# A change to a kernel

A Trainium2 kernel in Tile. Each change is traced through the code before it is run; then its result is given, and at the end why.

## The inputs

From the reference program:

~~~python
D_MODEL = 2048
BATCH = 1
SEQ = 256
DEPTH = 2
N_A_LAYERS = DEPTH // 2
N_B_LAYERS = DEPTH - N_A_LAYERS
RWKV_HEAD_DIM = 64
RWKV_HEADS = D_MODEL // RWKV_HEAD_DIM
DECAY_LORA = max(32, int(round(1.8 * D_MODEL ** 0.5 / 32)) * 32)
AAA_LORA = max(32, int(round(1.8 * D_MODEL ** 0.5 / 32)) * 32)
GATE_LORA = max(32, int(round(0.6 * D_MODEL ** 0.8 / 32)) * 32)
N_MIX = 6
GN_EPS = 64e-5
L2_EPS = 1e-12
HEAD_DIM = 64
N_Q_HEADS = D_MODEL // HEAD_DIM
N_KV_HEADS = max(1, N_Q_HEADS // 8)
Q_PER_KV = N_Q_HEADS // N_KV_HEADS
WINDOW = 128
BLOCK = 128
ROPE_THETA = 10000.0
D_FF = 4 * D_MODEL
RMS_EPS = 1e-6
kernel_name = "yoco_rwkv7_swa_sink_hybrid"
_drawn_inputs = setup_inputs
def setup_inputs(seed: int = 0) -> dict:
    key = jax.random.key(seed)
    ks = list(jax.random.split(key, 40))
    f32 = jnp.float32
    nxt = lambda: ks.pop()
    nrm = lambda shape, scale: jax.random.normal(nxt(), shape, f32) * scale
    D, nA, nB = D_MODEL, N_A_LAYERS, N_B_LAYERS
    H, N = RWKV_HEADS, RWKV_HEAD_DIM
    return {
        "x": nrm((BATCH, SEQ, D), 1.0),
        "a_norm": 1.0 + nrm((nA, D), 0.02),
        "a_mix": jax.random.uniform(nxt(), (nA, N_MIX, D), f32),
        "a_w_rkv": nrm((nA, 3, D, D), D ** -0.5),
        "a_w0": jax.random.uniform(nxt(), (nA, D), f32, -6.0, 0.0),
        "a_w1": nrm((nA, D, DECAY_LORA), D ** -0.5),
        "a_w2": nrm((nA, DECAY_LORA, D), 0.1 * DECAY_LORA ** -0.5),
        "a_a0": nrm((nA, D), 0.5),
        "a_a1": nrm((nA, D, AAA_LORA), D ** -0.5),
        "a_a2": nrm((nA, AAA_LORA, D), 0.1 * AAA_LORA ** -0.5),
        "a_g1": nrm((nA, D, GATE_LORA), D ** -0.5),
        "a_g2": nrm((nA, GATE_LORA, D), GATE_LORA ** -0.5),
        "a_k_k": 0.85 + nrm((nA, D), 0.05),
        "a_k_a": 1.0 + nrm((nA, D), 0.05),
        "a_r_k": nrm((nA, H, N), 0.1),
        "a_ln_x_w": 1.0 + nrm((nA, D), 0.02),
        "a_ln_x_b": nrm((nA, D), 0.02),
        "a_w_out": nrm((nA, D, D), D ** -0.5),
        "mlp_norm": 1.0 + nrm((DEPTH, D), 0.02),
        "mlp_w_up": nrm((DEPTH, D, D_FF), D ** -0.5),
        "mlp_w_down": nrm((DEPTH, D_FF, D), D_FF ** -0.5),
        "kv_norm": 1.0 + nrm((D,), 0.02),
        "w_kv": nrm((D, 2 * N_KV_HEADS * HEAD_DIM), D ** -0.5),
        "k_norm": 1.0 + nrm((HEAD_DIM,), 0.02),
        "b_norm": 1.0 + nrm((nB, D), 0.02),
        "b_w_q": nrm((nB, D, N_Q_HEADS * HEAD_DIM), D ** -0.5),
        "b_q_norm": 1.0 + nrm((nB, HEAD_DIM), 0.02),
        "b_sinks": nrm((nB, N_Q_HEADS), 0.5),
        "b_w_o": nrm((nB, N_Q_HEADS * HEAD_DIM, D), (N_Q_HEADS * HEAD_DIM) ** -0.5),
    }
def setup_inputs(seed=0):
    import zlib
    import numpy as np
    out = dict(_drawn_inputs(seed))
    spreads = {}
    factors = {'a_norm': 2.826,
     'a_w1': 8.0,
     'a_w2': 8.0,
     'a_k_k': 2.78,
     'a_ln_x_w': 5.281,
     'a_ln_x_b': 5.145,
     'kv_norm': 8.0,
     'k_norm': 8.0,
     'b_norm': 8.0,
     'b_q_norm': 8.0,
     'b_sinks': 64.0}
    for name, (base, spread) in spreads.items():
        noise = np.random.default_rng([zlib.crc32(name.encode()), seed]).standard_normal(out[name].shape)
        drawn = base * np.exp(spread * noise) if base else spread * noise
        out[name] = __import__('jax').numpy.asarray(drawn.astype(out[name].dtype))
    for name, factor in factors.items():
        out[name] = (out[name] * factor).astype(out[name].dtype)
    return out
~~~

## The kernel

This version passes the check below. Parts that the changes do not touch are left out, as marked.

~~~python
import math
from collections import deque
from itertools import chain
from contextlib import ExitStack
import numpy as np
import concourse.bass as bass
import concourse.tile as tile
from concourse import mybir
F32 = mybir.dt.float32
F32R = mybir.dt.float32r
AF = mybir.ActivationFunctionType
ALU = mybir.AluOpType
AX = mybir.AxisListType
P = 128
T = 256
D = 2048
KT = D // P
NPAIR = 16
NCH = 4
FF = 8192
RMS_EPS = 1e-6
GN_EPS = 64e-5
EM = math.exp(-0.5)
NXA, NXB = 32, 16
F1 = (5.0, 0.7, 3.0, 2.5, 3.0)
FM = 1.4
FS = 1.3
SIDE = 0.6
LW = 17.0
LP = 4.5
M0 = 17
SUB = 12
PH, PR = 6, (5, 8)
PG = 4
PB = dict(acc=2, ps=2, mg=2, y=1, gn=1)
WB = dict(rv=3, bt=2, st=2, sv=2, ta=2, sq=2, ei=2, nr=2, mk=1)
VECS = ["a_norm", "mix0", "mix1", "mix2", "mix3", "mix4", "mix5", "w0", "a0", "k_k", "k_a", "r_k",
        "ln_w", "ln_b", "mlp_norm0", "kv_norm", "b_norm", "mlp_norm1"]
VI = {n: i for i, n in enumerate(VECS)}
def _consts():
    c = {}
    p = np.arange(P)
    c["ident"] = np.eye(P)
    c["hsel"] = p[:, None] // 64 == np.arange(2)[None, :]
    c["bones"] = (p[:, None] // 64 == p[None, :] // 64).astype(np.float32)
    s = p[:, None] % 64
    t = np.arange(64)[None, :]
    c["msc"] = np.concatenate([s <= t, s < t], axis=1)
    c["strict"] = s < t
    c["off16"] = (s // 32 == t // 32) & (s // 16 < t // 16)
    sm = np.ones((P, NCH, 65))
    sm[:, :, 0] = 0
    c["scan"] = sm.reshape(P, -1)
    return _pack(c)
def _consts2():
    c = {}
    i = np.arange(P)[:, None]
    j = np.arange(P)[None, :]
    neg = -1e30
    own = np.where(j <= i, 0.0, neg)
    prev = np.where(j > i, 0.0, neg)
    c["amask"] = np.concatenate([own, prev, own], axis=1)
    half = 32
    inv = np.power(np.float32(10000.0), -np.arange(half, dtype=np.float32) / np.float32(half)).astype(np.float32)
    ang = np.arange(T, dtype=np.float32)[:, None] * inv[None, :]
    for nm, f in (("cos", np.cos), ("sin", np.sin)):
        v = f(ang.astype(np.float64)).astype(np.float32).reshape(2, P, half).transpose(1, 0, 2)
        c[nm] = v.reshape(P, 64)
    return _pack(c)
def _pack(c):
    at, parts, off = {}, [], 0
    for k, v in c.items():
        v = np.asarray(v, np.float32)
        at[k] = (off, v.shape[1])
        off += v.shape[1]
        parts.append(v)
    return np.ascontiguousarray(np.concatenate(parts, axis=1)), at
CST, CAT = _consts()
CST2, CAT2 = _consts2()
S1W = 7 * T + 4
def s1_views(x):
    def c3(a, w=64):
        return x[:, a:a + NCH * w].rearrange("p (c t) -> p c t", c=NCH)
    bk = x[:, 2 * T:4 * T].rearrange("p (c a t) -> p c a t", c=NCH, a=2)
    return c3(0), c3(T), bk, x[:, 4 * T:5 * T], c3(5 * T, 65), c3(6 * T + 4)
class K:
    def __init__(self, tc, d, out, stop=None, dbg=None):
        self.tc, self.nc, self.d, self.out, self.stop, self.dbg = tc, tc.nc, d, out, stop, dbg or {}
    def c(self, name):
        o, w = CAT[name]
        return self.cst[:, o:o + w]
    def c2(self, name):
        o, w = CAT2[name]
        return self.cst2[:, o:o + w]
    def vec(self, name, kt):
        i = VI[name] * KT + kt
        return self.par[:, i:i + 1]
    def xlt(self, name, dt=F32R, tag="xa"):
        shape = [P, 2, T] if dt == F32R else [P, 512]
        return self.xl.tile(shape, dt, tag=tag, bufs=NXA if tag == "xa" else NXB, name=name)
    def t2(self, tag, name):
        return self.wk.tile([P, 512], F32, tag=tag, bufs=WB[tag], name=name)
    def ps(self, name, tag="ps"):
        return self.pp.tile([P, 512], F32, tag=tag, bufs=PB[tag], name=name)
    def acc(self, name):
        self.nacc += 1
        return self.ps(name, self.acc_tags[self.nacc % len(self.acc_tags)])
    def split(self, raw, q, name):
        return self.high_low(raw[q // 2][:, (q % 2) * 512:(q % 2 + 1) * 512], name)
    def high_low(self, src, name):
        nc = self.nc
        k, n = src.shape
        wh = self.wsp.tile([P, 512], F32R, tag="wh", name=f"wh_{name}")[:k, :n]
        wl = self.wsp.tile([P, 512], F32R, tag="wl", name=f"wl_{name}")[:k, :n]
        nc.scalar.activation(wh, src, AF.Copy)
        nc.vector.tensor_tensor(wl, src, wh.bitcast(F32), ALU.subtract)
        return wh, wl
    def load(self, src, name):
        raws = []
        for a in range(0, src.shape[1], 1024):
            b = min(a + 1024, src.shape[1])
            raw = self.wraw.tile([P, 1024], F32, tag="raw", name=f"raw_{name}_{a}")
            self.nc.sync.dma_start(raw[:, :b - a], src[:, a:b])
            raws.append(raw)
        return raws
    def gemm_c(self, src, xt, name):
        nc = self.nc
        raw = self.load(src.rearrange("p k c -> p (k c)"), name)
        ps = self.acc(f"ps_{name}")
# ... lines 130 to 143 left out
        pss = [self.acc(f"ps_{name}_{t}") for t in range(2)]
        nk = 4 * len(srcs)
        def part(t, kb, wh, wl):
            tt = slice(t * P, (t + 1) * P)
            nc.tensor.matmul(pss[t], xt[kb][:, 0, tt], wh, start=(kb == 0), stop=False)
            nc.tensor.matmul(pss[t], xt[kb][:, 1, tt], wh, start=False, stop=False)
            nc.tensor.matmul(pss[t], xt[kb][:, 0, tt], wl, start=False, stop=(kb == nk - 1))
# ... lines 151 to 164 left out
    def rsqrt(self, v, n, name):
        y = self.sm.tile([P, n], F32, tag=f"ry{n}", bufs=2, name=f"y_{name}")
        self.nc.gpsimd.tensor_tensor(y, v, self.mhalf[:, :n], ALU.pow)
        return y
    def rstd(self, h, name, vector=False):
        nc = self.nc
        ss = self.sm.tile([P, 2, 4], F32, tag="ss", name=f"ss_{name}")
        for n in range(4):
            for t in range(2):
# ... lines 174 to 176 left out
                else:
                    junk = self.sm.tile([P, 512], mybir.dt.bfloat16, tag="junk", name=f"junk_{name}{t}{n}")
# ... lines 179 to 183 left out
        v = self.sm.tile([P, 2], F32, tag="ssv", name=f"v_{name}")
# ... lines 185 to 187 left out
    def rstd_row(self, rs, name):
        nc = self.nc
        ps = self.ps(f"rb_{name}")
        for t in range(2):
            dg = self.sm.tile([P, P], F32, tag="dg", name=f"dg_{name}{t}")
            nc.vector.tensor_scalar(dg, self.c("ident"), rs[:, t:t + 1], None, ALU.mult)
            nc.tensor.matmul(ps[:, t * P:(t + 1) * P], self.ones, dg, start=True, stop=True)
        rb = self.sm.tile([P, T], F32, tag="rb", name=f"rbs_{name}")
        nc.scalar.activation(rb, ps[:, :T], AF.Copy)
        return rb
    def xT(self, h, gains, name, tags, banks=("ps",)):
        res = [[] for _ in gains]
        for g in range(KT // 2):
            self.xT_part(g, h, gains, name, tags, banks, res)
        return res
    def xT_part(self, g, h, gains, name, tags, banks, res):
        nc = self.nc
        ps = self.ps(f"xT_{name}{g}", banks[g % len(banks)])
# ... lines 206 to 219 left out
    def run(self):
        tc, nc, d = self.tc, self.nc, self.d
        with ExitStack() as es:
            self.cp = es.enter_context(tc.tile_pool(name="cp", bufs=1))
            self.xl = es.enter_context(tc.tile_pool(name="xl", bufs=1))
            self.wraw = es.enter_context(tc.tile_pool(name="wraw", bufs=4))
            self.wsp = es.enter_context(tc.tile_pool(name="wsp", bufs=3))
            self.cst = self.cp.tile([P, CST.shape[1]], F32, name="cst")
            self.par = self.cp.tile([P, len(VECS) * KT], F32, name="par")
            self.ones = self.cp.tile([P, P], F32, name="ones")
# ... lines 230 to 233 left out
            self.mhalf = self.cp.tile([P, 8], F32, name="mhalf")
            h = None
            nc.vector.memset(self.mhalf, -0.5)
            self.pp = es.enter_context(tc.tile_pool(name="pp", bufs=1, space=bass.MemoryType.PSUM))
            self.nacc = 0
            for stop, accs, part in (("rwkv", ("acc",), self.rwkv_in_order),
# ... lines 240 to 243 left out
                with tc.tile_pool(name=f"sm{stop}", bufs=1) as self.sm:
# ... lines 245 to 248 left out
    def store(self, h):
        for t in range(2):
            for n in range(4):
                self.nc.sync.dma_start(self.out[t * P:(t + 1) * P, n * 512:(n + 1) * 512], h[t][n])
    def load_h(self, name, eng):
        h = [[None] * 4 for _ in range(2)]
        for n in range(4):
            for t in range(2):
                h[t][n] = self.xlt(f"{name}{t}{n}", F32)
                eng[t].dma_start(h[t][n], self.d["x"][t * P:(t + 1) * P, n * 512:(n + 1) * 512])
        return h
    def rwkv_in_order(self, h):
        with self.tc.manual_schedule(engines={mybir.EngineType.PE}):
            return self.rwkv()
# ... lines 263 to 276 left out
    def drain(self, gen):
        for _ in gen:
            pass
    def product(self, src, xt, name, done, bank="acc"):
        nc = self.nc
        src = src.rearrange("p k c -> p (k c)")
        ps = self.ps(f"ps_{name}", bank)
        for q in range(4):
            if q % 2 == 0:
                raw = self.load(src[:, 512 * q:512 * q + 1024], f"{name}_{q}")
            wh, wl = self.split(raw, q % 2, f"{name}_{q}")
            for j in range(4):
                kt = 4 * q + j
                nc.tensor.matmul(ps, wh[:, j * P:(j + 1) * P], xt[kt].rearrange("p a t -> p (a t)"),
                                 start=(kt == 0), stop=False, skip_group_check=True)
                nc.tensor.matmul(ps[:, :T], wl[:, j * P:(j + 1) * P], xt[kt][:, 0, :],
                                 start=False, stop=(kt == KT - 1), skip_group_check=True)
                if kt == KT - 1:
                    done(ps)
                yield 0.32
    def rwkv(self):
        tc, nc, d = self.tc, self.nc, self.d
        with ExitStack() as es:
            wk = es.enter_context(tc.tile_pool(name="wk", bufs=1))
            dr = es.enter_context(tc.tile_pool(name="dr", bufs=1, space=bass.MemoryType.DRAM))
# ... lines 302 to 304 left out
            self.sp = [dr.tile([2, P, S1W - T], F32, name=f"sp{c}") for c in range(NPAIR // 2)]
            self.za = [dr.tile([64, 32, 64], F32, name=f"za{i}") for i in range(2)]
            self.zx = [dr.tile([4, 32, 32, 64], F32, name=f"zx{i}") for i in range(2)]
            hv = self.cp.tile([P, 4 * KT], F32, name="hv")
            def pv(name):
                i = VI[name] * KT
                return self.par[:, i:i + KT]
# ... lines 312 to 316 left out
            self.bones = self.cp.tile([P, P], F32R, name="bones")
            nc.vector.tensor_copy(self.bones, self.c("bones"))
            x = self.load_h0
            rs = self.rstd(x, "x", True)
            gm = self.cp.tile([P, 2 * KT], F32, name="gm")
            nc.vector.tensor_tensor(gm[:, KT:], pv("a_norm"), pv("mix1"), ALU.mult)
            nc.vector.tensor_tensor(gm[:, :KT], pv("a_norm"), gm[:, KT:], ALU.subtract)
            dgs = []
            for t in range(2):
                dgs.append(self.sm.tile([P, P], F32, tag="dgx", bufs=2, name=f"dgx{t}"))
                nc.vector.tensor_scalar(dgs[t], self.c("ident"), rs[:, t:t + 1], None, ALU.mult)
            xn = [None] * KT
            xps = [None] * (KT // 2)
            def transposes(g):
                xps[g] = ps = self.ps(f"xT{g}", ("ps", "ps", "y", "gn")[g % 4])
                for jj in range(2):
                    kt = 2 * g + jj
                    for t in range(2):
                        nc.tensor.matmul(ps[:, jj * T + t * P:jj * T + (t + 1) * P],
                                         x[t][kt // 4][:, (kt % 4) * P:(kt % 4 + 1) * P], dgs[t], start=True, stop=True)
            for g in range(4):
                transposes(g)
            def lerp(i, kt, dst):
                nc.vector.scalar_tensor_tensor(dst, xn[kt][:, T:], self.vec(f"mix{i}", kt), xn[kt][:, :T],
                                               ALU.mult, ALU.add)
            def lerp_pool(i, kt, dst):
                nc.scalar.activation(dst, xn[kt][:, T:], AF.Copy, scale=self.vec(f"mix{i}", kt))
                nc.gpsimd.tensor_tensor(dst, dst, xn[kt][:, :T], ALU.add)
            def lerp_hl(i, nm, kt, f):
                lf = wk.tile([P, T], F32, tag="lf", bufs=3, name=f"lf{nm}{kt}")
                f(i, kt, lf)
                o = self.xlt(f"l{nm}{kt}")
                nc.scalar.activation(o[:, 0, :], lf, AF.Copy)
                nc.vector.tensor_tensor(o[:, 1, :], lf, o[:, 0, :].bitcast(F32), ALU.subtract)
                return o
            def key_done(s):
                ks = self.t2("rv", f"k_{s}").rearrange("p (j t) -> p j t", j=2)
                return ks, [lambda ps, j=j: self.join(ks[:, j], ps, f"k{2 * s + j}") for j in range(2)]
            xk = [None] * KT
            kss = {}
            first = []
            for s in range(2):
                kss[s], done = key_done(s)
                for j in range(2):
                    first.append(self.product(d["wrkv"][1, 2 * s + j], xk, f"k{2 * s + j}", done[j], ("acc", "mg")[s]))
            def lora1(i, wname, m, nm, bank, lf_, tags, lfs=None):
                per = 1024 // m // 4 * 4
                groups = [(a, min(a + P, m)) for a in range(0, m, P)]
                ps = self.ps(f"ps_{nm}", bank)
                pss = [ps[:, T * j:T * j + T] for j in range(len(groups))]
                lfs = {} if lfs is None else lfs
                for kt in range(KT):
                    if kt % per == 0:
                        raw = self.load(d[wname][:, kt:kt + per, :].rearrange("p k c -> p (k c)"), f"{nm}{kt}")[0]
                    for k in range(kt, min(kt + 4, KT)):
                        if k not in lfs:
                            lfs[k] = self.t2(tags[k % len(tags)], f"lf{nm}{k}")[:, :T]
                            lf_(i, k, lfs[k])
                    lf = lfs[kt]
                    o = (kt % per) * m
                    for (a, b), ps in zip(groups, pss):
                        nc.tensor.matmul(ps[:b - a], raw[:, o + a:o + b], lf, start=(kt == 0 and a == 0),
                                         stop=(kt == KT - 1), skip_group_check=True)
                    if kt == KT - 1:
                        lora_out[nm] = pss
                    yield 0.43 * len(groups)
            lora_out = {}
            self.hwa = [wk.tile([96, 2, T], F32R, name=f"hwa{i}") for i in range(2)]
            loras = (lora1(3, "w1", 96, "w1", "ps", lerp_pool, ("st", "bt")),
                     lora1(4, "a1", 96, "a1", "ps", lerp, ("sv", "mk")))
            def lora_block(n):
                for _ in range(n):
                    for gen in loras:
                        next(gen)
            def first_lerp(i, kt, dst):
                src = xps[kt // 2][:, (kt % 2) * T:(kt % 2 + 1) * T]
                nc.scalar.activation(dst, src, AF.Copy, scale=gm[:, kt:kt + 1])
                nc.vector.scalar_tensor_tensor(dst[:, 1:], src[:, :T - 1], gm[:, KT + kt:KT + kt + 1], dst[:, 1:],
                                               ALU.mult, ALU.add)
            for q in range(4):
                for kt in range(4 * q, 4 * q + 4):
# ... lines 398 to 400 left out
                    nc.scalar.activation(xn[kt][:, :T], src, AF.Copy, scale=self.vec("a_norm", kt))
                    nc.gpsimd.tensor_tensor(xn[kt][:, T + 1:], xn[kt][:, :T - 1], xn[kt][:, 1:T], ALU.subtract)
                    nc.gpsimd.tensor_scalar(xn[kt][:, T:T + 1], xn[kt][:, 0:1], -1.0, None, ALU.mult)
                if q < 2:
                    transposes(2 * q + 4)
                    transposes(2 * q + 5)
                if q == 3:
                    lora_block(8)
                for gen in first:
                    for j in range(4):
                        next(gen)
            for gen in first:
                self.drain(gen)
            lora_block(8)
            for gen in loras:
                self.drain(gen)
            hwa = self.pair2("sv", "hwa")[:96]
            nc.scalar.activation(hwa[:, 0], lora_out["w1"][0][:96], AF.Tanh)
            nc.scalar.activation(hwa[:, 1], lora_out["a1"][0][:96], AF.Copy)
            nc.scalar.activation(self.hwa[0], hwa, AF.Copy)
            nc.vector.tensor_tensor(self.hwa[1], hwa, self.hwa[0].bitcast(F32), ALU.subtract)
            lfg, gt = {}, {}
            def lerp_g(kt):
                if kt % 2 == 0:
                    gt[kt // 2] = self.xlt(f"lg{kt // 2}", F32)
                lfg[kt] = gt[kt // 2][:, kt % 2 * T:kt % 2 * T + T]
                lerp_pool(5, kt, lfg[kt])
            def g_lora():
                yield from lora1(5, "g1", 256, "g1", "acc", None, (), lfg)
                sg = self.pair2("rv", "sg")
                for j, gp in enumerate(lora_out["g1"]):
                    nc.scalar.activation(sg[:, j, :], gp, AF.Tanh, scale=0.5)
                nc.vector.tensor_scalar(sg, sg, 0.5, 0.5, ALU.mult, ALU.add)
                self.sg = [wk.tile([P, 2, T], F32R, name=f"sg{i}") for i in range(2)]
                nc.scalar.activation(self.sg[0], sg, AF.Copy)
                nc.vector.tensor_tensor(self.sg[1], sg, self.sg[0].bitcast(F32), ALU.subtract)
            def take(gen, n):
                for _ in range(n):
                    c = next(gen, None)
                    if c is None:
                        return
                    yield c
# ... lines 443 to 450 left out
            def rv_product(p, i):
                if p not in rvs:
                    rvs[p] = self.t2("rv", f"rv{p}")
                dst = rvs[p][:, :T] if i == 0 else rvs[p][:, T:]
                nm = ("r", "v")[i // 2]
                yield from self.product(d["wrkv"][i, p], (xr, xv)[i // 2], f"{nm}{p}",
                                        lambda ps: self.join(dst, ps, f"{nm}{p}"))
# ... lines 458 to 460 left out
            def step(i):
                if 4 * s + i >= M0:
                    next(merge)
            for s in range(8):
                if s < 6:
                    kss[s + 2], done = key_done(s + 2)
                    for j in range(2):
                        self.queue.append(self.product(d["wrkv"][1, 2 * s + 4 + j], xk, f"k{2 * s + 4 + j}", done[j]))
                else:
                    self.queue.append(rv_product(s - 6, 0))
                    self.queue.append(take(gl, (8, 9)[s - 6]))
                if s == 0:
                    for kt in range(KT):
                        self.side.append(lambda kt=kt: xr.__setitem__(kt, lerp_hl(0, "r", kt, lerp)))
                if s == 6:
                    for kt in range(KT):
                        self.side.append(lambda kt=kt: lerp_g(kt))
                    for kt in range(4):
                        self.side.popleft()()
                    for kt in range(KT):
                        self.side.append(lambda kt=kt: xv.__setitem__(kt, lerp_hl(2, "v", kt, lerp_pool)))
                ks = kss.pop(s)
                side2 = self.key_norm(2 * s, ks, side)
# ... lines 484 to 511 left out
            def products():
                while stream:
                    p, i = stream.popleft()
                    yield from rv_product(p, i)
                    if i == 2:
                        ready.add(p)
            def need(p):
                while p not in ready:
                    next(gp, None)
            gp = products()
            self.queue.append(gp)
            def merge_steps(n):
                for _ in range(n):
                    next(merge)
                    self.fill(FM)
# ... lines 527 to 535 left out
            def start(w):
                self.queue.append(take(w, 28))
                yield 0.0
# ... lines 539 to 558 left out
                def hopf():
                    hop[0] += 1
                    t = target
                    while extra and extra[0][0] <= hop[0]:
                        g = extra.popleft()[1]
                        t -= next(g, 0.0)
                    if t > 0:
                        self.fill(t)
# ... lines 567 to 575 left out
            def evac_n(n):
                def evac(t, ps):
                    xr = self.t2("rv", f"xr{t}{n}")
                    nc.scalar.dma_start(xr, d["x"][t * P:(t + 1) * P, n * 512:(n + 1) * 512])
                    h[t][n] = self.xlt(f"h{t}{n}", F32, "xa")
                    nc.vector.tensor_tensor(h[t][n], xr, ps, ALU.add)
                return evac
# ... lines 583 to 597 left out
            return h
    def out_part(self, w, n, zs, out, bank):
        nc, d = self.nc, self.d
        pss = [self.ps(f"ps_wo{n}_{t}", bank) for t in range(2)]
# ... lines 602 to 615 left out
    def three(self, out, w, x, start, stop):
        for i, (a, b) in enumerate(((0, 0), (0, 1), (1, 0))):
            self.nc.tensor.matmul(out, w[a], x[b], start=(start and i == 0), stop=(stop and i == 2))
    def join(self, dst, ps, name):
        nc = self.nc
        lo = self.wk.tile([P, T], F32, tag="lo", bufs=1, name=f"lo_{name}")
        nc.scalar.activation(lo, ps[:, T:], AF.Copy)
        nc.vector.tensor_tensor(dst, ps[:, :T], lo, ALU.add)
    def pair2(self, tag, name):
        return self.t2(tag, name).rearrange("p (j t) -> p j t", j=2)
    def key_low(self, p):
        nc, d, wk = self.nc, self.d, self.wk
        J = range(2)
        pd = wk.tile([P, 2, NCH, 65], F32, tag="pd", bufs=1, name=f"pd{p}")
        nc.gpsimd.memset(pd[:, :, :, 0:1], 0.0)
        ta = self.pair2("ta", f"ta{p}")
        raw = self.wraw.tile([P, 1024], F32, tag="raw", name=f"raw_wa{p}")[:96, :512]
# ... lines 633 to 646 left out
        return pd, ta
    def c4(self, x):
        return x.rearrange("p (c t) -> p c t", c=NCH)
    def key_norm(self, p, k, side):
        nc = self.nc
        J = range(2)
        pd, ta = side
        sq = self.pair2("sq", f"sq{p}")
# ... lines 655 to 662 left out
        v8 = self.sm.tile([P, 8], F32, tag="v8", bufs=2, name=f"v8_{p}")
        nc.vector.tensor_scalar(v8, pn[:, :8], 1e-24, None, ALU.max)
        rn = self.rsqrt(v8, 8, f"kn{p}")
        R = self.t2("nr", f"R{p}").rearrange("p (a h e) -> p a h e", a=4, h=2)
        nc.scalar.activation(R.rearrange("p a h e -> p (a h) e"), rn.unsqueeze(2).broadcast_to([P, 8, 64]), AF.Copy,
                             scale=-1.0)
        S1 = [self.wk.tile([P, S1W], F32, tag="S1", bufs=2, name=f"S1_{p + j}") for j in J]
        V = [s1_views(x) for x in S1]
        for j in J:
            nc.scalar.activation(V[j][4], pd[:, j], AF.Exp, scale=-0.5 * EM)
        Ei = self.pair2("ei", f"ei{p}")
        nc.scalar.activation(Ei.rearrange("p j (c t) -> p j c t", c=NCH), pd[:, :, :, 1:], AF.Exp, scale=0.5 * EM)
        for j in J:
            kp = V[j][3]
            nc.gpsimd.tensor_scalar(kp, ta[:, j], self.hv[:, 32 + p + j:33 + p + j],
                                    self.hv[:, 48 + p + j:49 + p + j], ALU.mult, ALU.add)
            nc.gpsimd.tensor_tensor(kp, k[:, j], kp, ALU.mult)
            for h, sl in enumerate((slice(0, 64), slice(64, 128))):
                nc.gpsimd.tensor_tensor(V[j][2][sl, :, 1 - h, :], self.c4(kp)[sl], self.c4(Ei[:, j])[sl], ALU.mult)
        return R, S1, V, ta, Ei, sq
    def key_mid(self, p, k, side):
        nc = self.nc
        J = range(2)
        R, S1, V, ta, Ei, sq = side
        pb = self.ps(f"nb{p}", "gn").rearrange("p (j t) -> p j t", j=2)
        for t in range(2):
            for j in J:
                nc.tensor.transpose(pb[:, j, t * P:(t + 1) * P], R[:, t * 2 + j].rearrange("p h e -> p (h e)"),
                                    self.c("ident"))
        kk, u = sq, ta
        for j in J:
            nc.vector.scalar_tensor_tensor(kk[:, j], k[:, j], self.vec("k_k", p + j), pb[:, j], ALU.mult, ALU.mult)
        nc.vector.scalar_tensor_tensor(u, ta, 1.0, kk, ALU.add, ALU.mult)
        for j in J:
            _, A, BK, kp, E, _ = V[j]
            nc.gpsimd.tensor_tensor(A, self.c4(kk[:, j]), E[:, :, 0:64], ALU.mult)
            for h, sl in enumerate((slice(0, 64), slice(64, 128))):
                nc.vector.scalar_tensor_tensor(BK[sl, :, h, :], self.c4(u[:, j])[sl], -0.5, self.c4(Ei[:, j])[sl],
                                               ALU.mult, ALU.mult)
            nc.sync.dma_start(self.sp[p // 2][j, :, :S1W - 2 * T], S1[j][:, T:S1W - T])
        return V
    def key_high(self, p, V, ats):
        nc, wk = self.nc, self.wk
        H = [slice(0, 64), slice(64, 128)]
        for j in range(2):
            q = p + j
            _, A, BK, _, _, _ = V[j]
            ps = self.ps(f"at{q}", ("y", "gn")[j]).rearrange("p (c t) -> p c t", t=64)[:, :NCH]
            for c in range(NCH):
                for h in range(2):
                    nc.tensor.matmul(ps[H[h], c, :], BK[H[h], c, h, :], A[H[h], c, :], start=True, stop=True)
            AT = wk.tile([P, NCH, 64], F32, tag="t1", bufs=10, name=f"AT{q}")
            nc.vector.tensor_tensor(AT, ps, self.c("strict").unsqueeze(1).broadcast_to([P, NCH, 64]), ALU.mult)
            za = self.za[(q // 4) % 2]
            for h in range(2):
                a = h * 16 + (q % 4) * 4
                with self.tc.high_priority():
                    nc.sync.dma_start(za[:, a:a + 4, :], AT[H[h]])
            ats[q] = AT
    def substitute(self, g):
        nc = self.nc
        za, zx = self.za[g % 2], self.zx[g % 2]
        sub = [slice(16 * b, 16 * b + 16) for b in range(4)]
        blk = [slice(32 * b, 32 * b + 32) for b in range(4)]
        iv = [self.t2("ei", f"iv0{g}"), self.t2("nr", f"iv1{g}")]
        At, pr, Vf, Uf = [x[:, a:a + T] for x in iv for a in (0, T)]
        At, U, V = [x.rearrange("p (s t) -> p s t", s=16) for x in (At, Uf, Vf)]
        for b in range(4):
            nc.sync.dma_start(At[blk[b]], za[sub[b], :, sub[b]].rearrange("s q t -> q s t"))
        nc.gpsimd.memset(Uf, 0.0)
        nc.gpsimd.memset(Uf[:, 0:256:17], 1.0)
        for t in range(1, 16):
            yield
# ... lines 736 to 743 left out
    def merges(self, c, ats):
        nc = self.nc
        H = [slice(0, 64), slice(64, 128)]
        lo, hi = [[slice(64 * h + a, 64 * h + a + 32) for h in range(2)] for a in (0, 32)]
        A, B = slice(0, 32), slice(32, 64)
        full = slice(0, 64)
        g, i0 = c // 2, c % 2 * 2
        def two(tag, nm):
            x = self.t2(tag, f"{nm}{c}")
            return x, x.rearrange("p (i c t) -> p i c t", i=2, c=NCH)
        tx, ty = ("st", "bt") if c < 5 else ("sq", "nr")
        X, XT = two(tx, "X"), two(ty, "XT")
# ... lines 756 to 762 left out
        for i in range(2):
            nc.gpsimd.tensor_tensor(off[:, i], ats[2 * c + i],
                                    self.c("off16").unsqueeze(1).broadcast_to([P, NCH, 64]), ALU.mult)
        def mm(nm, po, k, L, m, R, n):
            ps = self.ps(f"{nm}{c}", "mg").rearrange("p (i c t) -> p i c t", i=2, c=NCH)
            for i in range(2):
                for j in range(NCH):
                    for h in range(2):
                        nc.tensor.matmul(ps[po[h], i, j, n], L[i][k[h], j, m], R[k[h], i, j, n], start=True, stop=True)
            return ps
        def each(x):
            return [x[:, i] for i in range(2)]
        X = X[1]
# ... lines 776 to 778 left out
        ps = mm("x16_", lo, lo, each(XT[1]), A, Qv, A)
# ... lines 780 to 784 left out
        ps = mm("p32_", hi, lo, at, B, X, A)
# ... lines 786 to 789 left out
        ps = mm("xt32_", lo, hi, each(Qv), A, XT[1], B)
# ... lines 791 to 795 left out
    def prep_load(self, p):
        S1 = self.wk.tile([P, S1W], F32, tag="S1", bufs=2, name=f"S1b_{p}")
        self.nc.sync.dma_start(S1[:, T:], self.sp[p // 2][p % 2])
        return {"S1": S1}
    def prep(self, p, rv, st):
        nc, wk = self.nc, self.wk
        S1 = st["S1"]
        R, A, BK, kp, E, XT = s1_views(S1)
        RA = S1[:, :2 * T].rearrange("p (a c t) -> p c a t", a=2, c=NCH)
        H = [slice(0, 64), slice(64, 128)]
        r, v = rv[:, :T], rv[:, T:]
        nc.vector.tensor_tensor(R, self.c4(r), E[:, :, 1:], ALU.mult)
        SC = [[None] * NCH for _ in range(2)]
        msc = self.c("msc")
        pss = [self.ps(f"sc{p}{h}").rearrange("p (c t) -> p c t", c=NCH) for h in range(2)]
        for c in range(NCH):
            for h in range(2):
                nc.tensor.matmul(pss[h][:, c, :], BK[H[h], c].rearrange("p a t -> p (a t)"), RA[H[h], c],
                                 start=True, stop=True)
        for a in (0, 2):
            for h in range(2):
                x = wk.tile([P, 2, P], F32, tag="t1", bufs=10, name=f"SC{p}{h}{a}")
                nc.vector.tensor_tensor(x, pss[h][:, a:a + 2], msc.unsqueeze(1).broadcast_to([P, 2, P]), ALU.mult)
                nc.gpsimd.tensor_copy(x[H[h], :, 64:], A[H[h], a:a + 2])
                SC[h][a], SC[h][a + 1] = x[:, 0], x[:, 1]
        yield 1.75
        kr = [H[1], H[0]]
        idh = [self.c("ident")[x, x] for x in H]
        ST = self.t2("st", f"ST{p}").rearrange("p (c h t) -> p c h t", c=NCH, h=2)
        SV = self.t2("sv", f"SV{p}").rearrange("p (c h t) -> p c h t", c=NCH, h=2)
        BT = self.t2("bt", f"BT{p}").rearrange("p (h c t) -> p h c t", c=NCH, h=2)
        pss = [self.ps(f"bt{p}{h}").rearrange("p (c t) -> p c t", t=64) for h in range(2)]
        for c in range(NCH):
            for h in range(2):
                nc.tensor.transpose(pss[h][:, c, :], BK[H[h], c].rearrange("p a t -> p (a t)"), idh[h])
            nc.tensor.transpose(pss[0][:, 4 + c, :], rv[H[0], T - 64 + 64 * c:T + 64 + 64 * c], idh[0])
            nc.tensor.transpose(pss[1][:64, 4 + c, :], v[H[1], 64 * c:64 * c + 64], idh[1])
        for h in range(2):
            nc.scalar.activation(ST[kr[h], :, h, :], pss[h][kr[h], 4:8, :], AF.Copy)
            nc.scalar.activation(BT[:, h], pss[h][:, :4, :], AF.Copy)
            nc.gpsimd.tensor_copy(SV[kr[h], :, h, :], ST[kr[h], :, h, :])
        st.update(R=R, E=E, XT=XT, SC=SC, ST=ST, SV=SV, BT=BT)
        yield 0.9
    def bonus(self, p, rv, st):
        nc = self.nc
        r, v = rv[:, :T], rv[:, T:]
        ob = self.t2("ei", f"ob{p}")
        self.ob[p] = ob
        bv = ob[:, T:]
        nc.vector.scalar_tensor_tensor(bv, r, self.vec("r_k", p), s1_views(st["S1"])[3], ALU.mult, ALU.mult)
        bps = self.ps(f"bon{p}")
        bh = self.wk.tile([P, 2, T], F32R, tag="nr", bufs=WB["nr"], name=f"bh{p}")
# ... lines 848 to 853 left out
    def chain(self, p, st, hop):
        nc, wk = self.nc, self.wk
        H = [slice(0, 64), slice(64, 128)]
        kr = [H[1], H[0]]
        R, E, XT, SC, ST, SV, BT = (st[n] for n in ("R", "E", "XT", "SC", "ST", "SV", "BT"))
        yps = self.ps(f"y{p}", "y")
        for c in range(NCH):
# ... lines 861 to 867 left out
            G = wk.tile([P, 64], F32, tag="G", bufs=2, name=f"G{p}{c}")
# ... lines 869 to 880 left out
            if c < NCH - 1:
# ... lines 882 to 891 left out
                if c < NCH - 2:
                    Se = wk.tile([P, 64], F32, tag="Se", bufs=2, name=f"Se{p}{c}")
# ... lines 894 to 900 left out
    def post(self, p, yps, ob):
        nc, wk = self.nc, self.wk
        y3 = self.c4(yps[:, :T])
        mu = wk.tile([P, NCH], F32, tag="mu", name=f"mu{p}")
# ... lines 905 to 910 left out
        var = wk.tile([P, NCH], F32, tag="var", name=f"var{p}")
# ... lines 912 to 916 left out
    def post_pe(self, p, post, zs):
        nc = self.nc
        raw = self.load(self.d["g2"][p].rearrange("p a c -> p (a c)"), f"g2_{p}")[0][:, :2 * P]
# ... lines 920 to 922 left out
        H = [slice(0, 64), slice(64, 128)]
        o, bv = ob[:, :T], ob[:, T:]
        ps = self.ps(f"yt{p}", "gn")
# ... lines 926 to 940 left out
    def mlp(self, h, layer, xtag, htag):
        tc, nc, d = self.tc, self.nc, self.d
        with ExitStack() as es:
            mp = es.enter_context(tc.tile_pool(name=f"mlp{layer}", bufs=3))
            xt = self.xt0[0] if layer == 0 else self.xT(h, ["mlp_norm1"], "m1", [(xtag, xtag)])[0]
            rb = self.rstd_row(self.rstd(h, f"m{layer}"), f"m{layer}")
            for c in range(4):
                hid = []
                for f in range(16):
                    ff = 16 * c + f
                    ps = self.gemm_c(d["up"][layer, ff], xt, f"u{layer}_{ff}")
                    u = mp.tile([P, T], F32, tag="u", name=f"u{layer}_{ff}")
                    w = mp.tile([P, T], F32, tag="w", name=f"w{layer}_{ff}")
# ... lines 954 to 962 left out
                    def evac(t, ps, n=n):
                        nc.vector.tensor_tensor(h[t][n], h[t][n], ps, ALU.add)
                    self.gemm_t([d["down"][layer, 4 * c + g, n] for g in range(4)], hid, f"d{layer}_{c}{n}", evac)
        return h
    def attention(self, h):
        tc, nc, d = self.tc, self.nc, self.d
        with ExitStack() as es:
            ap = es.enter_context(tc.tile_pool(name="ap", bufs=1))
            a2 = es.enter_context(tc.tile_pool(name="a2", bufs=2))
            self.cst2 = ap.tile([P, CST2.shape[1]], F32, name="cst2")
            nc.scalar.dma_start(self.cst2, d["cst2"])
            self.rowv = ap.tile([P, 160], F32, name="rowv")
# ... lines 975 to 978 left out
            for nm, o in (("k", 0), ("q", 64)):
                g = self.rowv[:, o:o + 64]
                for t in range(2):
                    cs = self.c2("cos")[:, t * 32:(t + 1) * 32]
                    sn = self.c2("sin")[:, t * 32:(t + 1) * 32]
                    tb = ap.tile([P, 2, 64], F32, name=f"tab_{nm}{t}")
# ... lines 985 to 989 left out
            def norm_rope(src, nh, t, nm, dst, name):
                sq = a2.tile([P, 512], F32, tag="sq", name=f"sq_{name}")[:, :nh * 64]
                s3 = src.rearrange("p (h e) -> p h e", e=64)
                nc.scalar.activation(sq, src, AF.Square)
                v = self.sm.tile([P, nh], F32, tag=f"qv{nh}", bufs=2, name=f"qv_{name}")
# ... lines 995 to 1006 left out
            vs = [ap.tile([P, T], F32, name=f"v_{t}") for t in range(2)]
            kT = [ap.tile([P, T], F32, name=f"kT_{g}") for g in range(4)]
            def kv_evac(t, ps):
                kv = a2.tile([P, 512], F32, tag="q", name=f"k_{t}")
                k = kv[:, :T]
                nc.scalar.activation(k, ps[:, :T], AF.Copy, scale=rs[:, t:t + 1])
                nc.scalar.activation(vs[t], ps[:, T:], AF.Copy, scale=rs[:, t:t + 1])
                kd = a2.tile([P, 4, 2, 64], F32, tag="qr", name=f"kd_{t}")
                norm_rope(k, 4, t, "k", [kd[:, :, 0, :], kd[:, :, 1, :]], f"k{t}")
                ps = self.ps(f"kT{t}", "y")
                for g in range(4):
                    nc.tensor.transpose(ps[:, g * P:(g + 1) * P], kd[:, g].rearrange("p a e -> p (a e)"), self.c("ident"))
                for g in range(4):
                    nc.scalar.activation(kT[g][:, t * P:(t + 1) * P], ps[:, g * P:(g + 1) * P], AF.Copy)
# ... lines 1021 to 1023 left out
            def project(n):
                qT = a2.tile([P, 4, T], F32, tag="qT", bufs=3, name=f"qT{n}")
                def q_evac(t, ps):
                    q = a2.tile([P, 512], F32, tag="q", name=f"q{n}{t}")
                    with tc.high_priority():
                        nc.scalar.activation(q, ps, AF.Copy, scale=rs[:, t:t + 1])
                    qr = a2.tile([P, 512], F32, tag="qr", name=f"qr{n}{t}")
                    norm_rope(q, 8, t, "q", [qr.rearrange("p (h e) -> p h e", e=64)], f"q{n}{t}")
                    ps = self.ps(f"qT{n}{t}", "y")
                    for j in range(4):
                        nc.tensor.transpose(ps[:, j * P:(j + 1) * P], qr[:, j * P:(j + 1) * P], self.c("ident"))
                    nc.scalar.activation(qT[:, :, t * P:(t + 1) * P], ps.rearrange("p (j t) -> p j t", j=4), AF.Copy)
# ... lines 1036 to 1063 left out
                def evac(t, ps, n=n):
                    nc.vector.tensor_tensor(h[t][n], h[t][n], ps, ALU.add)
# ... lines 1066 to 1072 left out
    def softmax(self, a2, qT, kT, a, bank):
        nc = self.nc
        sl = (slice(0, P), slice(P, 384))
        mx, ng, den, es = (self.sm.tile([P, 2, 2], F32, tag=n, bufs=2, name=f"{n}{a}")
# ... lines 1077 to 1080 left out
        for i in range(2):
# ... lines 1082 to 1085 left out
            s = a2.tile([P, 384], F32, tag="s", bufs=4, name=f"s{a + i}")
# ... lines 1087 to 1100 left out
        for i in range(2):
# ... lines 1102 to 1106 left out
            r = a2.tile([P, 384], F32, tag="pt", bufs=4, name=f"pts{a + i}")
# ... lines 1108 to 1126 left out
    def cols(w):
        n, k, m = w.shape
        return ac(w.reshape(n, KT, P, m // P, P).transpose(0, 3, 2, 1, 4))
    def rows(w):
        k, m = w.shape[-2:]
        w = w.reshape(-1, k // 512, 4, P, m // 512, 512).transpose(0, 1, 4, 3, 2, 5)
        return ac(w)
# ... lines 1134 to 1140 left out
def build(arrays, stop=None):
    import concourse.bacc as bacc
    nc = bacc.Bacc("TRN2", target_bir_lowering=False, num_devices=1)
    d = {n: nc.dram_tensor(f"in_{n}", list(a.shape), F32, kind="ExternalInput").ap() for n, a in arrays.items()}
    out = nc.dram_tensor("out_0", (T, D), F32, kind="ExternalOutput").ap()
    with tile.TileContext(nc, schedule_with_timeline_sim=True) as tc:
        K(tc, d, out, stop).run()
    return nc
def kernel(**inputs):
    from concourse.bass_utils import run_bass_kernel_spmd
    arrays = _layout(inputs)
    nc = build(arrays)
    r = run_bass_kernel_spmd(nc, [{f"in_{n}": a for n, a in arrays.items()}], core_ids=[0])
    return r.results[0]["out_0"].reshape(1, T, D)
~~~

## The check

Each version is built for the chip and then run in the instruction-level simulator with its race detector on. The run must end, and the outputs must be finite and agree with the reference within bounds. A version can fail by a data race, a semaphore race, a deadlock, NaN or inf, wrong values, a read of memory that it has not written, or a refusal by the build. The simulator fills memory that was never written with NaN and refuses most reads of bytes that still belong to an earlier tile. Tile gives a tile its slot at its first write; tiles of one tag take their slots in the order in which the code first writes them, while other ready work may be reordered; a deadlock over slots is found when the kernel is built. The race detector takes semaphore waits and drains, with what follows from them, as order. Queue order serves between TensorE's matmuls and transposes, except in the row-tile case below; on another engine it does not order a compute instruction's write after an earlier compute instruction's read, whatever the distance. It also counts as data races, when nothing orders them, two engines on one PSUM bank and 32-partition quadrant, reads included; two matmuls from different row tiles of one tiling mode into one bank and quadrant; and two Pool instructions in which different Q7 cores both read or both write the same 16 partitions, the cores being counted from each operand's start partition. A wait on an engine's compute instruction covers its earlier compute instructions. Most reads of SBUF or PSUM bytes last written under another tensor's name are refused, padding included.

## Change 1, to the kernel above

~~~diff
--- before.py
+++ after.py
@@ -33,7 +33,7 @@
 PH, PR = 6, (5, 8)
 PG = 4
 PB = dict(acc=2, ps=2, mg=2, y=1, gn=1)
-WB = dict(rv=3, bt=2, st=2, sv=2, ta=2, sq=2, ei=2, nr=2, mk=1)
+WB = dict(rv=3, bt=2, st=2, sv=2, ta=2, sq=2, ei=2, nr=2, mk=1, iv=1)
 VECS = ["a_norm", "mix0", "mix1", "mix2", "mix3", "mix4", "mix5", "w0", "a0", "k_k", "k_a", "r_k",
         "ln_w", "ln_b", "mlp_norm0", "kv_norm", "b_norm", "mlp_norm1"]
 VI = {n: i for i, n in enumerate(VECS)}
@@ -77,12 +77,21 @@
     return np.ascontiguousarray(np.concatenate(parts, axis=1)), at
 CST, CAT = _consts()
 CST2, CAT2 = _consts2()
-S1W = 7 * T + 4
+S1W = 7 * T + 68
+BKW = 9 * 64
 def s1_views(x):
     def c3(a, w=64):
         return x[:, a:a + NCH * w].rearrange("p (c t) -> p c t", c=NCH)
-    bk = x[:, 2 * T:4 * T].rearrange("p (c a t) -> p c a t", c=NCH, a=2)
-    return c3(0), c3(T), bk, x[:, 4 * T:5 * T], c3(5 * T, 65), c3(6 * T + 4)
+    o = 2 * T + BKW
+    return c3(0), c3(T), x[:, 2 * T:o], x[:, o:o + T], c3(o + T, 65), c3(o + 2 * T + 4)
+def bk_b(bk):
+    return bk[:, 64:].rearrange("p (c a t) -> p c a t", c=NCH, a=2)[:, :, 0, :]
+def bk_k(bk, h):
+    sl = slice(64 * h, 64 * h + 64)
+    return bk[sl, 64 * (1 - h):64 * (9 - h)].rearrange("p (c a t) -> p c a t", c=NCH, a=2)[:, :, 1 - h, :]
+def bk_both(bk, h, c):
+    a = 64 * (2 * c + 1 - h)
+    return bk[64 * h:64 * h + 64, a:a + 128]
 class K:
     def __init__(self, tc, d, out, stop=None, dbg=None):
         self.tc, self.nc, self.d, self.out, self.stop, self.dbg = tc, tc.nc, d, out, stop, dbg or {}
@@ -321,9 +330,9 @@
             gm = self.cp.tile([P, 2 * KT], F32, name="gm")
             nc.vector.tensor_tensor(gm[:, KT:], pv("a_norm"), pv("mix1"), ALU.mult)
             nc.vector.tensor_tensor(gm[:, :KT], pv("a_norm"), gm[:, KT:], ALU.subtract)
-            dgs = []
+            dgx, dgs = self.t2("sq", "dgx"), []
             for t in range(2):
-                dgs.append(self.sm.tile([P, P], F32, tag="dgx", bufs=2, name=f"dgx{t}"))
+                dgs.append(dgx[:, t * P:(t + 1) * P])
                 nc.vector.tensor_scalar(dgs[t], self.c("ident"), rs[:, t:t + 1], None, ALU.mult)
             xn = [None] * KT
             xps = [None] * (KT // 2)
@@ -359,14 +368,14 @@
                 kss[s], done = key_done(s)
                 for j in range(2):
                     first.append(self.product(d["wrkv"][1, 2 * s + j], xk, f"k{2 * s + j}", done[j], ("acc", "mg")[s]))
-            def lora1(i, wname, m, nm, bank, lf_, tags, lfs=None):
-                per = 1024 // m // 4 * 4
+            def lora1(i, wname, m, nm, bank, lf_, tags, lfs=None, raw=None):
+                per = KT if raw else 1024 // m // 4 * 4
                 groups = [(a, min(a + P, m)) for a in range(0, m, P)]
                 ps = self.ps(f"ps_{nm}", bank)
                 pss = [ps[:, T * j:T * j + T] for j in range(len(groups))]
                 lfs = {} if lfs is None else lfs
                 for kt in range(KT):
-                    if kt % per == 0:
+                    if kt % per == 0 and per < KT:
                         raw = self.load(d[wname][:, kt:kt + per, :].rearrange("p k c -> p (k c)"), f"{nm}{kt}")[0]
                     for k in range(kt, min(kt + 4, KT)):
                         if k not in lfs:
@@ -382,8 +391,9 @@
                     yield 0.43 * len(groups)
             lora_out = {}
             self.hwa = [wk.tile([96, 2, T], F32R, name=f"hwa{i}") for i in range(2)]
-            loras = (lora1(3, "w1", 96, "w1", "ps", lerp_pool, ("st", "bt")),
-                     lora1(4, "a1", 96, "a1", "ps", lerp, ("sv", "mk")))
+            low = [wk.tile([P, S1W], F32, tag="S1", bufs=2, name=f"low_{n}")[:, :KT * 96] for n in ("w1", "a1")]
+            loras = (lora1(3, "w1", 96, "w1", "ps", lerp_pool, ("st", "bt"), raw=low[0]),
+                     lora1(4, "a1", 96, "a1", "ps", lerp, ("sv", "mk"), raw=low[1]))
             def lora_block(n):
                 for _ in range(n):
                     for gen in loras:
@@ -405,13 +415,16 @@
                     transposes(2 * q + 4)
                     transposes(2 * q + 5)
                 if q == 3:
-                    lora_block(8)
+                    lora_block(4)
                 for gen in first:
                     for j in range(4):
                         next(gen)
+                if q == 0:
+                    for w, n in zip(low, ("w1", "a1")):
+                        nc.sync.dma_start(w, d[n].rearrange("p k c -> p (k c)"))
             for gen in first:
                 self.drain(gen)
-            lora_block(8)
+            lora_block(12)
             for gen in loras:
                 self.drain(gen)
             hwa = self.pair2("sv", "hwa")[:96]
@@ -469,7 +482,7 @@
                 else:
                     self.queue.append(rv_product(s - 6, 0))
                     self.queue.append(take(gl, (8, 9)[s - 6]))
-                if s == 0:
+                if s == 2:
                     for kt in range(KT):
                         self.side.append(lambda kt=kt: xr.__setitem__(kt, lerp_hl(0, "r", kt, lerp)))
                 if s == 6:
@@ -674,11 +687,12 @@
         nc.scalar.activation(Ei.rearrange("p j (c t) -> p j c t", c=NCH), pd[:, :, :, 1:], AF.Exp, scale=0.5 * EM)
         for j in J:
             kp = V[j][3]
+            nc.gpsimd.memset(V[j][2].rearrange("p (s t) -> p s t", t=64)[:, 0:9:8, :], 0.0)
             nc.gpsimd.tensor_scalar(kp, ta[:, j], self.hv[:, 32 + p + j:33 + p + j],
                                     self.hv[:, 48 + p + j:49 + p + j], ALU.mult, ALU.add)
             nc.gpsimd.tensor_tensor(kp, k[:, j], kp, ALU.mult)
             for h, sl in enumerate((slice(0, 64), slice(64, 128))):
-                nc.gpsimd.tensor_tensor(V[j][2][sl, :, 1 - h, :], self.c4(kp)[sl], self.c4(Ei[:, j])[sl], ALU.mult)
+                nc.gpsimd.tensor_tensor(bk_k(V[j][2], h), self.c4(kp)[sl], self.c4(Ei[:, j])[sl], ALU.mult)
         return R, S1, V, ta, Ei, sq
     def key_mid(self, p, k, side):
         nc = self.nc
@@ -696,9 +710,7 @@
         for j in J:
             _, A, BK, kp, E, _ = V[j]
             nc.gpsimd.tensor_tensor(A, self.c4(kk[:, j]), E[:, :, 0:64], ALU.mult)
-            for h, sl in enumerate((slice(0, 64), slice(64, 128))):
-                nc.vector.scalar_tensor_tensor(BK[sl, :, h, :], self.c4(u[:, j])[sl], -0.5, self.c4(Ei[:, j])[sl],
-                                               ALU.mult, ALU.mult)
+            nc.vector.scalar_tensor_tensor(bk_b(BK), self.c4(u[:, j]), -0.5, self.c4(Ei[:, j]), ALU.mult, ALU.mult)
             nc.sync.dma_start(self.sp[p // 2][j, :, :S1W - 2 * T], S1[j][:, T:S1W - T])
         return V
     def key_high(self, p, V, ats):
@@ -710,7 +722,7 @@
             ps = self.ps(f"at{q}", ("y", "gn")[j]).rearrange("p (c t) -> p c t", t=64)[:, :NCH]
             for c in range(NCH):
                 for h in range(2):
-                    nc.tensor.matmul(ps[H[h], c, :], BK[H[h], c, h, :], A[H[h], c, :], start=True, stop=True)
+                    nc.tensor.matmul(ps[H[h], c, :], bk_b(BK)[H[h], c, :], A[H[h], c, :], start=True, stop=True)
             AT = wk.tile([P, NCH, 64], F32, tag="t1", bufs=10, name=f"AT{q}")
             nc.vector.tensor_tensor(AT, ps, self.c("strict").unsqueeze(1).broadcast_to([P, NCH, 64]), ALU.mult)
             za = self.za[(q // 4) % 2]
@@ -724,7 +736,7 @@
         za, zx = self.za[g % 2], self.zx[g % 2]
         sub = [slice(16 * b, 16 * b + 16) for b in range(4)]
         blk = [slice(32 * b, 32 * b + 32) for b in range(4)]
-        iv = [self.t2("ei", f"iv0{g}"), self.t2("nr", f"iv1{g}")]
+        iv = [self.t2("ei", f"iv0{g}"), self.t2("iv", f"iv1{g}")]
         At, pr, Vf, Uf = [x[:, a:a + T] for x in iv for a in (0, T)]
         At, U, V = [x.rearrange("p (s t) -> p s t", s=16) for x in (At, Uf, Vf)]
         for b in range(4):
@@ -810,7 +822,7 @@
         pss = [self.ps(f"sc{p}{h}").rearrange("p (c t) -> p c t", c=NCH) for h in range(2)]
         for c in range(NCH):
             for h in range(2):
-                nc.tensor.matmul(pss[h][:, c, :], BK[H[h], c].rearrange("p a t -> p (a t)"), RA[H[h], c],
+                nc.tensor.matmul(pss[h][:, c, :], bk_both(BK, h, c), RA[H[h], c],
                                  start=True, stop=True)
         for a in (0, 2):
             for h in range(2):
@@ -827,7 +839,7 @@
         pss = [self.ps(f"bt{p}{h}").rearrange("p (c t) -> p c t", t=64) for h in range(2)]
         for c in range(NCH):
             for h in range(2):
-                nc.tensor.transpose(pss[h][:, c, :], BK[H[h], c].rearrange("p a t -> p (a t)"), idh[h])
+                nc.tensor.transpose(pss[h][:, c, :], bk_both(BK, h, c), idh[h])
             nc.tensor.transpose(pss[0][:, 4 + c, :], rv[H[0], T - 64 + 64 * c:T + 64 + 64 * c], idh[0])
             nc.tensor.transpose(pss[1][:64, 4 + c, :], v[H[1], 64 * c:64 * c + 64], idh[1])
         for h in range(2):
~~~

### Trace

1. The hunks in order.
- `WB`: new tag `iv`, one slot of [128, 512] fp32.
- `S1W` goes from 1796 to 1860. BK becomes nine 64-column slots with views `bk_b`, `bk_k`, `bk_both`.
- `dgs` moves from pool `sm` (tag `dgx`) into one tile of tag `sq`.
- `lora1` takes `raw`; with it `per = KT` and no `wraw` load.
- `low`: two tiles of tag `S1` holding w1 and a1, 1536 columns each.
- `lora_block` 8+8 becomes 4+12; two sync DMAs fill `low` after q == 0.
- The r-lerps are queued at s == 2, not s == 0 (tags `lf`, `xa`).
- `key_norm`: new GpSimd memset of slots 0 and 8; k written through `bk_k`.
- `key_mid`: two VectorE writes of b become one over 128 partitions.
- `key_high`, `prep`: matmul and transpose operands use the new views.
- `substitute`: `iv1` moves from tag `nr` to `iv`.

2. Layout of S1. `o = 512 + 576 = 1088`. R is 0..255, A 256..511, BK 512..1087, kp 1088..1343, E 1344..1603 (4×65), XT 1604..1859. The end equals `S1W` = 1792 + 68 = 1860. The spill reads `S1[j][:, T:S1W - T]` = 256..1603, 1348 columns, into `sp[..., :S1W - 2 * T]` = 1348 columns. `sp` is 1604 wide, so XT sits at sp columns 1348..1603. Its writer is in the left-out part of `merges`; the diff leaves it unchanged, and whether it is phrased in `S1W` is not printed.

3. BK slots. `bk_b` starts at column 64 and takes a = 0: slots 1, 3, 5, 7 on all partitions. `bk_k(h=0)`: columns 64..575, a = 1, slots 2, 4, 6, 8 on partitions 0-63. `bk_k(h=1)`: columns 0..511, a = 0, slots 0, 2, 4, 6 on partitions 64-127. `bk_both(h=0, c)` starts at slot 2c+1: c=0 gives slots 1,2, c=3 gives 7,8, that is [b, k]. `bk_both(h=1, c)` starts at slot 2c: c=0 gives 0,1, c=3 gives 6,7, that is [k, b]. The old code had b at index h and k at 1−h: [b, k] for h=0, [k, b] for h=1. The order matches, so `msc`, `SC` and `BT` keep their meaning. Each operand is a contiguous [64, 128] fp32 SBUF run starting at partition 0 or 64, legal as a stationary operand.

4. Does the spill read unwritten bytes? Slot 0 on partitions 0-63 and slot 8 on partitions 64-127 hold neither b nor k, yet the DMA reads them. The memset on `[:, 0:9:8, :]` writes slots 0 and 8 on all 128 partitions under `S1_{p+j}`, which closes the read.

5. The memset's neighbours on GpSimd. The k writes overlap it: slot 8 on partitions 0-63, slot 0 on 64-127. For h=1 the output starts at partition 64, so by the check's counting cores 0-3 write what cores 4-7 wrote in the memset. Is that pair unordered? It is a write after write on the same bytes of one tile, which Tile tracks. There is also a chain: the k write reads `kp`, written by two Pool instructions placed after the memset, and a wait on a Pool instruction covers the earlier ones in its queue. That second cover depends on the scheduler keeping the memset ahead; the tracked overlap does not. The other pair, h=0 and h=1 writes, touches disjoint partitions. The memset against `kp` writes uses the same core for each partition.

6. The merged b write. Inputs `u` and `Ei` both start at partition 0, and the output does too, so the rule on Vector inputs in different quadrants (the Trainium skill, VectorE: DVE Perf Modes) is met. Its bytes are odd slots, disjoint from the Pool writes. The removed per-half instructions produced the same bytes' only writer; `key_high` and the spill now depend on the single one.

7. `dgx` in tag `sq`. Columns 0..127 and 128..255 are written by VectorE, then read as the moving operand of `transposes`. Columns 256..511 are never read. The last readers are `transposes(6)` and `(7)` at q == 1. The next `sq` tiles come from `key_norm`, with two slots: `sq0` takes the free one and `sq2` takes dgx's after release, long before. No cycle forms.

8. `lora1` with `raw`. `KT if raw else ...` tests an access pattern for truth. A Python object is true by default, or by a length of 128; whether the class refuses the test the Trainium skill does not say. With per = 16, `o = kt * 96`: kt=0 gives 0..95, kt=8 gives 768..863, kt=15 gives 1440..1535, inside 1536. The source has k = 16, c = 96, as the old slices `kt:kt + 8` show. For g1, `raw` is None, per = 4 < 16, and the loads run as before. Steps: 4 + 12 = 16 yields per generator, then `drain`.

9. Slots of `S1`. The `low` tiles are first written at q == 0, before any read at q == 3, and take both slots. They are released after the kt=15 matmuls, which precede the s loop in PE order. `S1_0` and `S1_1` need them only in `key_norm(0)`. Later tiles in those slots write 256..1603 before the spill reads, and `prep_load` loads 256..1859 and `prep` writes R before `RA` is read. No byte of `low` is read under a new name. On the sync queue the two DMAs wait for no slot and no data.

10. Lerp look-ahead with the new split. At q == 3 kt runs 0..3 and creates `lf` up to k=6. Tags `st`, `bt` give four slots. `sv`, `mk` give three: k=3 needs `mk` after matmul kt=1, although it is traced at kt=0. If ScalarE, GpSimd or VectorE were held in code order this would block, but `manual_schedule` names PE only, and matmul kt=1 needs only lf1. k=5 waits for kt=3, k=7 for kt=5, each earlier in PE order than its own reader. The chain resolves for any split. All `xn` are traced before `lora_block(4)`.

11. `iv1`. One slot: `iv1{g+1}` waits for the readers of `iv1{g}`. The tail of `substitute` is left out, as is the code that interleaves the generators. The move relieves `nr`.

12. r-lerps at s == 2. `rv_product(0, 0)` is queued at s == 6 and indexes `xr[kt]`. The four `popleft` calls at s == 6 expect `lerp_g` at the head, so the 16 r entries must be consumed during s = 2..5. `fill` is left out, so the rate cannot be counted.

13. Space. Per partition: `iv` +2048 B, `S1` +2×256 B, `dgx` −1024 B, net +1536 B. The total cannot be formed from the printed lines.

14. Weighing. No printed line yields a fault. Open points: the XT offset in `sp`, the truth test, SBUF room, the drain of `side` before s == 6, a slot cycle on `iv`. The riskiest new access is the spill's read of slots 0 and 8, closed by the `0:9:8` memset, with its cross-core overlap ordered as a tracked write after write. The forecast is a pass.

Verdict before the run: it passes the check (chance of passing: 72 in 100).

### Result

The version passed the check.

## Why change 1 passed

A near version read memory that it had not written, or went out of bounds:

~~~text
RuntimeError: Attempt to read data for sbuf tensor S1_0_778 (id: 180) accessed memory that's potentially conflicting with
  - low_w1_175 (line 394, 
~~~

From that version to this one:

~~~diff
--- before.py
+++ after.py
@@ -688,4 +688,5 @@
         for j in J:
             kp = V[j][3]
+            nc.gpsimd.memset(V[j][2].rearrange("p (s t) -> p s t", t=64)[:, 0:9:8, :], 0.0)
             nc.gpsimd.tensor_scalar(kp, ta[:, j], self.hv[:, 32 + p + j:33 + p + j],
                                     self.hv[:, 48 + p + j:49 + p + j], ALU.mult, ALU.add)
~~~

The weak place is the new BK layout. With `BKW = 9 * 64`, `bk_b` fills slots 1, 3, 5, 7 on all partitions. `bk_k` fills slots 2, 4, 6, 8 on partitions 0-63 and slots 0, 2, 4, 6 on 64-127. Slot 0 on 0-63 and slot 8 on 64-127 get neither. The rule comes from the check and the message: most reads of SBUF or PSUM bytes last written under another tensor's name are refused, padding included. The spill `nc.sync.dma_start(self.sp[p // 2][j, :, :S1W - 2 * T], S1[j][:, T:S1W - T])` reads columns 256..1603, which covers slot 0 (512..575) and slot 8 (1024..1087). The memset on `[:, 0:9:8, :]` writes both under `S1_{p + j}` first.

The near version lacks only that line. `S1_0` takes a slot of tag `S1` last held by `low_w1`, whose DMA wrote columns 0..1535, so both gaps still held w1 weights. The message names `S1_0_778` and `low_w1_175` but not the reader, which is likely the spill. The same spill stands in the earlier kernel, where b and k filled all eight slots on both halves. In the printed code `bk_both` never addresses the gaps, so the stale bytes would likely not reach a result on the chip (not run).

The trace in hindsight. Step 4 decided it: it found the two gaps, the spill that reads them and the memset that closes them. Step 9's finding that no byte of `low` is read under a new name depends on that memset. No step's finding is false here, but two asides are loose. Step 6's "same bytes" holds only on partitions 64-127, since b on partitions 0-63 moved up by 64 columns. Step 10's "would block" is at most a stall by the printed lines, since matmul kt=1 needs only lerps traced before k=3. Steps 2, 11 and 12 rested on left-out lines; step 8's truth test and step 10's scope of `manual_schedule` rested on guesses about the builder. The pass settles the truth test on `raw`, SBUF room, a slot cycle on `iv`, the filling of `xr` before `rv_product` reads it, the XT offset in `sp`, and the ordering of the memset against the k writes, for this build in the simulator.

To carry over. When a change re-lays views inside a tile so that partition halves use shifted slots, list per half which columns have a writer. Compare that list with every wide read of the tile, such as a spill DMA, above all where the tag's slot held another tensor before.
